# A change to a kernel

A Trainium2 kernel in Tile. Each change is traced through the code before it is run; then its result is given, and at the end why.

## The inputs

From the reference program:

~~~python
D_MODEL = 1024
BATCH = 1
SEQ = 256
DEPTH = 2
PLE_DIM = 256
MIX_WIDTH = D_MODEL
RET_HEAD_DIM = 128
RET_HEADS = (MIX_WIDTH // 2) // RET_HEAD_DIM
RET_WIDTH = RET_HEADS * RET_HEAD_DIM
MOBA_HEAD_DIM = 128
MOBA_HEADS = (MIX_WIDTH - RET_WIDTH) // MOBA_HEAD_DIM
MOBA_WIDTH = MOBA_HEADS * MOBA_HEAD_DIM
SPLIT_SIZES = [RET_WIDTH] * 4 + [MOBA_WIDTH] * 4
IN_WIDTH = sum(SPLIT_SIZES)
RET_CHUNK = 128
MOBA_BLOCK = 256
MOBA_TOPK = 3
MOBA_Q_CHUNK = 64
N_BUCKETS = 32
MAX_DISTANCE = 2048
ROPE_THETA = 10000.0
EPS = 1e-6
NEG_INF = -1e30
kernel_name = "hymba_retention_moba_hybrid"
_drawn_inputs = setup_inputs
def setup_inputs(seed: int = 0) -> dict:
    key = jax.random.key(seed)
    ks = jax.random.split(key, 12)
    f = jnp.float32
    nrm = jax.random.normal
    return {
        "x": nrm(ks[0], (BATCH, SEQ, D_MODEL), f),
        "p": nrm(ks[1], (DEPTH, BATCH, SEQ, PLE_DIM), f),
        "norm_g": 1.0 + 0.02 * nrm(ks[2], (DEPTH, D_MODEL), f),
        "w_in": nrm(ks[3], (DEPTH, D_MODEL, IN_WIDTH), f) * D_MODEL ** -0.5,
        "ret_norm_g": 1.0 + 0.02 * nrm(ks[4], (DEPTH, RET_WIDTH), f),
        "q_norm_g": 1.0 + 0.02 * nrm(ks[5], (DEPTH, MOBA_HEAD_DIM), f),
        "k_norm_g": 1.0 + 0.02 * nrm(ks[6], (DEPTH, MOBA_HEAD_DIM), f),
        "rel_bias": 0.5 * nrm(ks[7], (N_BUCKETS, MOBA_HEADS), f),
        "w_out": nrm(ks[8], (DEPTH, MIX_WIDTH, D_MODEL), f) * MIX_WIDTH ** -0.5,
        "w_ple": nrm(ks[9], (DEPTH, PLE_DIM, D_MODEL), f) * PLE_DIM ** -0.5,
        "ple_norm_g": 1.0 + 0.02 * nrm(ks[10], (DEPTH, D_MODEL), f),
        "w_ple_gate": nrm(ks[11], (DEPTH, D_MODEL, D_MODEL), f) * D_MODEL ** -0.5,
    }
def setup_inputs(seed=0):
    import zlib
    import numpy as np
    out = dict(_drawn_inputs(seed))
    spreads = {}
    factors = {'ret_norm_g': 5.927,
     'q_norm_g': 8.0,
     'k_norm_g': 8.0,
     'ple_norm_g': 4.621,
     'rel_bias': 5.015}
    for name, (base, spread) in spreads.items():
        noise = np.random.default_rng([zlib.crc32(name.encode()), seed]).standard_normal(out[name].shape)
        drawn = base * np.exp(spread * noise) if base else spread * noise
        out[name] = __import__('jax').numpy.asarray(drawn.astype(out[name].dtype))
    for name, factor in factors.items():
        out[name] = (out[name] * factor).astype(out[name].dtype)
    return out
~~~

## The kernel

This version passes the check below. Parts that the changes do not touch are left out, as marked.

~~~python
import collections
import math
from contextlib import ExitStack
import numpy as np
import concourse.bass as bass
import concourse.tile as tile
from concourse import mybir
from concourse._compat import with_exitstack
F32 = mybir.dt.float32
F32R = mybir.dt.float32r
U16 = mybir.dt.uint16
AF = mybir.ActivationFunctionType
ALU = mybir.AluOpType
AX = mybir.AxisListType
P = 128
D = 1024
S = 256
MT = S // P
KT = D // P
DEPTH = 2
H = 4
DH = 128
GW = 512
PLE = 256
N_BUCKETS = 32
MAX_DISTANCE = 2048
ROPE_THETA = 10000.0
EPS = 1e-6
NEG_INF = -1e30
RQ, RK, RV, RZ, MQ, MK, MV, MZ = range(8)
ORDER = (MQ, MK, RQ, RK, MZ, MV, RV, RZ)
WARM = 9
SPAN = 384
C_ROT = 0
C_DEC = MT * 2 * DH
C_END = C_DEC + H * 256
BLOCK = GW + S
Q_NG = 0
Q_RG = Q_NG + DEPTH * KT
Q_QG = Q_RG + DEPTH * H
Q_KG = Q_QG + DEPTH
Q_END = Q_KG + DEPTH
FIRST = 2 * S + Q_END
EARLY = {0: FIRST, "late": S, ("K", 0): GW, 1: BLOCK, ("K", 1): GW, **{k: BLOCK for k in range(2, KT)}}
PE, ACT, DVE, POOL, SP = range(5)
ROW = 0.227
LANES, LINE = 4, 4
TILE = 12 * ROW
HOP = 0.15
TURN = 0
AHEAD = 1.6
U_BUFS, W_BUFS, T_BUFS = 3, 2, 3
BUFS = dict(T=T_BUFS, V=1, G=1, PS=1)
S_BUFS, H_BUFS = 8, 5
LIFT = {("gen", 38): 4.0, ("rope", 3): -7.0, ("gen", 4): -4.0, ("gate", 1): 1.0, ("hr1", 3): 2.0}
class Chain:
    count = collections.Counter()
    def __init__(self, gen, key, at):
        self.gen, self.key, self.ready, self.done, self.on = gen, key, at, False, None
        self.name = gen.__name__, Chain.count[gen.__name__]
        Chain.count[gen.__name__] += 1
        self.next()
    def due(self):
        return (self.key() if callable(self.key) else self.key) + LIFT.get(self.name, 0.0)
    def next(self):
        try:
            self.want = next(self.gen)
        except StopIteration:
            self.want, self.done = None, True
class Mark:
    done, ready = False, 0.0
class Flow:
    def __init__(self, slots):
        self.clock = {PE: 0.0, ACT: 3.0, DVE: 1.0, POOL: 1.0, SP: 0.7}
        self.dma = 0.0
        self.live = []
        self.free_at = {k: [0.0] * n for k, n in slots.items()}
        self.lent, self.lending = [], False
        self.loaded, self.after_turn = 0.0, False
        self.end = 0.0
    def begin(self, gen, key, at=None):
        c = Chain(gen, key, self.clock[PE] + HOP if at is None else at)
        if not c.done:
            self.live.append(c)
        return c
    def reach(self, mark):
        mark.done, mark.ready = True, self.end
    def soon(self, slack):
        return self.clock[PE] + slack
    def can(self, c):
        eng, cost, take, after, mb = c.want
        r = c.ready if c.on in (None, eng) else c.ready + HOP
        for w in after:
            if not w.done:
                return None
            r = max(r, w.ready + HOP)
        for s in take:
            if not self.free_at[s]:
                return None
            r = max(r, min(self.free_at[s]))
        if mb is None:
            return r
        r = max(r, self.dma - self.backlog())
        if mb and callable(c.key) and r < c.due():
            for o in self.live:
                if o.want[0] == SP and o.want[4] == TURN:
                    t = self.can(o)
                    if t is not None and t < r + AHEAD:
                        r = max(r, t + 1.3)
        return r
    def backlog(self):
        return 9.0 if self.dma < 14 else 1.6 if self.dma < 60 else 0.7
    def pick(self):
# ... lines 114 to 119 left out
        for eng, cs in by.items():
            start = max(self.clock[eng], min(r for r, _ in cs))
            if best is None or start < best[0]:
                best = start, eng, cs
        if best is None:
            return None
        start, eng, cs = best
        return start, min((c for r, c in cs if r <= start), key=Chain.due)
    def lay(self, start, c):
        eng, cost, take, after, mb = c.want
        for s in take:
            t = min(self.free_at[s])
            self.free_at[s].remove(t)
            self.got = None
# ... lines 134 to 141 left out
        if mb is not None:
# ... lines 143 to 145 left out
            self.after_turn = not mb
            self.dma = max(self.dma, start + (1.3 if mb else 1.0)) + (rate * mb if mb else 1.4)
            c.ready = self.dma + (0.9 if mb else 0.65)
            if mb:
                self.loaded = start
            else:
                c.ready += 0.75 * max(0.0, self.loaded + 2.6 - start)
        c.next()
        if c.done:
            self.live.remove(c)
    def free(self, name, at=None):
        self.free_at[name].append(self.end if at is None else at)
    def lend(self, *names):
        t = self.end + 1e-6 * len(self.lent)
        for n in names:
            t = max(t, min(self.free_at[n]))
            self.free_at[n].remove(min(self.free_at[n]))
        self.back(names, t)
    def back(self, names, at):
        if names is None:
            self.free("w", at)
        elif self.lending:
            at += 1e-7
            self.free("w", at)
            self.lent.append((at, names))
        else:
            for n in names:
                self.free(n, at)
    def run(self):
        while (p := self.pick()) is not None and p[0] <= self.clock[PE]:
            self.lay(*p)
    def row(self, us):
        self.run()
        self.clock[PE] += us
    def force(self):
        p = self.pick()
        assert p is not None, [c.want for c in self.live]
        self.lay(*p)
    def need(self, c):
        while not c.done:
            self.force()
        self.clock[PE] = max(self.clock[PE], c.ready + HOP)
    def take(self, name):
        while not self.free_at[name]:
            self.force()
        t = min(self.free_at[name])
        self.free_at[name].remove(t)
        self.clock[PE] = max(self.clock[PE], t)
    def drain(self):
        while self.live:
            self.force()
def ask(eng, cost, take=(), after=(), mb=None):
    return eng, cost, take, after, mb
@with_exitstack
def tile_hybrid_trunk(ctx: ExitStack, tc: tile.TileContext, early, x, pT, ple_g, rel_bias,
                      w_in, w_out, w_ple, w_gate, consts, out):
    nc = tc.nc
    E_ = mybir.EngineType
    ctx.enter_context(tc.manual_schedule(engines={E_.PE, E_.SP, E_.Activation, E_.DVE, E_.Pool}))
    def pool(name, bufs, space=None):
        kw = {} if space is None else {"space": space}
        return ctx.enter_context(tc.tile_pool(name=name, bufs=bufs, **kw))
# ... lines 208 to 226 left out
    def small(n, name):
        return sm.tile([P, n], F32, name=name)
    par = cp.tile([P, Q_END], F32, name="par")
    warm = small(1, "warm")
    nc.vector.memset(warm, 0.0)
    nc.scalar.activation(warm, warm, AF.Tanh)
    ones = nc.const_aps.tensor(1.0, (P, GW), mybir.dt.bfloat16)
    ps0 = mix_p.tile([P, GW], F32, name="mix")
    for i in range(WARM):
        nc.tensor.matmul(ps0, ones[:, :P], ones, start=True, stop=True)
    flow.clock[PE] = 4.3
    x_t = xp.tile([P, MT, D], F32, name="x_t")
    cst = cp.tile([P, C_END], F32, name="cst")
    neghalf = cq.tile([P, 8], F32, name="neghalf")
    nc.vector.memset(neghalf, -0.5)
    rb = cr.tile([H, N_BUCKETS], F32, name="rb")
    cq.tile([P, 16], F32, name="gap")
    cs.tile([P, 48], F32, name="gap")
    ct.tile([P, 48], F32, name="gap")
    nc.scalar.dma_start(rb, rel_bias)
    qkg = cq.tile([P, DEPTH], F32, name="qkg")
    rot = cst[:, C_ROT:C_DEC].rearrange("p (m t d) -> p m t d", m=MT, t=2)
    dec = cst[:, C_DEC:C_END].rearrange("p (h n) -> p h n", h=H)
    tbias = cp.tile([P, H, S], F32, name="tb")
    def load(dst, src, mb, after=()):
        def gen():
            yield ask(SP, 0.45, after=after, mb=mb)
            nc.sync.dma_start(dst(), src())
            yield ask(SP, 0.0)
        return gen()
    class Stage:
        all, skip = [], 0
        def __init__(self, src):
            self.names = [None, None]
            self.i = len(Stage.all)
            Stage.all.append(self)
            self.parts = [None, None]
            self.chains = [None, None]
            self.src = src
            self.lead = [9.3] * 2
            if src is not None:
                for c in range(self.skip, 2):
                    self.chains[c] = flow.begin(self.gen(c), lambda c=c: due(2 * self.i + c) - self.lead[c], 0.0)
        def gen(self, c):
            yield ask(SP, 0.42, take=("wst",), mb=0.5)
            s = wst_p.tile([P, 2, GW], F32, name="wst")
# ... lines 273 to 276 left out
            if names == ("K2",):
                both = big.tile([P, 2, 2, GW], F32R, name="K2", bufs=1)
                hi, lo = both[:, 0], both[:, 1]
            else:
                hi, lo = (big.tile([P, 2, GW], F32R, name=n, bufs=BUFS[n]) for n in names) if names else (
                    wh_p.tile([P, 2, GW], F32R, name="wh"), wl_p.tile([P, 2, GW], F32R, name="wl"))
# ... lines 283 to 288 left out
        def part(self, c):
            now[0] = max(now[0], 2 * self.i + c)
            flow.need(self.chains[c])
            return self.parts[c]
        def free(self, c):
            flow.back(self.names[c], flow.clock[PE])
    now = [0]
    def due(i):
        return flow.clock[PE] + (i - now[0]) * TILE
    class Parts:
        def __init__(self):
            self.both = act_p.tile([P, KT, 2, S], F32R, name="a")
            self.hi, self.lo = self.both[:, :, 0], self.both[:, :, 1]
            self.made = {}
        def of(self, m, k):
            return (v[:, k, m * P:(m + 1) * P] for v in (self.hi, self.lo))
        def need(self, m, k):
            if (m, k) in self.made:
                flow.need(self.made.pop((m, k)))
    def columns(w, sl):
        t0, t1 = sl.start // P, sl.stop // P
        return bass.AP(tensor=w.tensor, offset=w.offset + (LANES - 1 - t0) * LINE,
                       ap=[w.ap[0], [-LINE, t1 - t0], [LANES * LINE, P // LINE], [1, LINE]])
    def lanes(w):
        return columns(w, slice(0, GW))
    def line_half(w, c0):
        return bass.AP(tensor=w.tensor, offset=w.offset + c0 + (LANES - 1) * LINE,
                       ap=[w.ap[0], [-LINE, LANES], [LANES * LINE, S // LANES // LINE], [1, LINE]])
    def mm3(ps, a, m, k, stage, kk, start, stop, cols=slice(0, GW)):
        a.need(m, k)
        wh, wl = stage.part(kk // 2)[kk % 2]
        ah, al = a.of(m, k)
        flow.row(3 * ROW * (cols.stop - cols.start) / GW)
        wh, wl = (lanes(w) if cols.stop - cols.start == GW else line_half(w, cols.start) for w in (wh, wl))
        nc.tensor.matmul(ps, ah, wh, start=start, stop=False)
        nc.tensor.matmul(ps, ah, wl, start=False, stop=False)
        nc.tensor.matmul(ps, al, wh, start=False, stop=stop)
    def bank(pool, name):
        flow.take(name)
        return pool.tile([P, GW], F32, name=name)
    groups = []
    def tick():
        while groups:
            conds, fn, banks, margin = groups[0]
            cs = [c for f in conds for c in f()]
            if any(c is None for c in cs) or not all(c.done and c.ready + margin <= flow.clock[PE] for c in cs):
                return
            if sum(t + (0 if conds else margin) <= flow.clock[PE] for t in flow.free_at["mix"]) < banks:
                return
            groups.pop(0)
            fn()
    def force_groups():
        while groups:
            conds, fn, *_ = groups.pop(0)
            for f in conds:
                for c in f():
                    flow.need(c)
            fn()
    a0 = Parts()
    gains = {}
    def early_block(key):
        at = sum(EARLY[k] for k in list(EARLY)[:list(EARLY).index(key)])
        return early[:, at:at + EARLY[key]]
    def first_block(k, home, at):
# ... lines 353 to 362 left out
        if k % 2 == 0:
            firsts["w"] = wh_p.tile([P, 2, GW], F32R, name="wh"), wl_p.tile([P, 2, GW], F32R, name="wl")
# ... lines 365 to 372 left out
        if k < 3:
            yield ask(DVE, 0.35)
            nc.vector.tensor_scalar(a0.hi[:, k], src, g, None, op0=ALU.mult)
        else:
            yield ask(ACT, 0.45)
            nc.scalar.activation(a0.hi[:, k], src, AF.Copy, scale=g)
        firsts[k, "a"] = flow.begin(first_input(k, src, g), k - (19.6 if k else 19.9), flow.end)
    def late_columns(home):
        w = home[:, :2 * FIRST].rearrange("p (t n) -> p t n", t=2)[:, :, :S]
        yield ask(SP, 0.43, mb=S / 2048)
        nc.sync.dma_start(w[:, 1], early_block("late"))
        w = w.rearrange("p t (l n) -> p t l n", n=2 * LINE)
        yield ask(ACT, 0.36)
        hi, lo = firsts["split"]
        nc.scalar.copy(hi[:, 1], w[:, 1])
        firsts[0, "lo"] = flow.begin(first_low(0, w, hi, lo), -19.7, flow.end + HOP)
    def key_block(k):
        yield ask(SP, 0.43, take=() if k else ("wst",), mb=0.25)
        if not k:
            firsts["K"] = wst_p.tile([P, 2, GW], F32, name="wst")
# ... lines 393 to 395 left out
        if not k:
            firsts["Kw"] = wh_p.tile([P, 2, GW], F32R, name="wh"), wl_p.tile([P, 2, GW], F32R, name="wl")
# ... lines 398 to 404 left out
    def key_half(src, hi, lo):
        yield ask(DVE, 0.35)
        nc.vector.tensor_copy(hi[:, S:], src[:, S:])
        firsts["K", 0, "lo"] = flow.begin(key_low(0, src, hi, lo), -19.6, flow.end + HOP)
    def key_low(k, src, hi, lo):
        yield ask(DVE, 0.605)
        nc.vector.tensor_tensor(lo, src, hi.bitcast(F32), op=ALU.subtract)
        if k:
            flow.free("wst")
    def first_done(k):
        firsts["left", k] = firsts.get(("left", k), 2) - 1
        if k >= 4 and not firsts["left", k]:
            flow.free("wst")
    def first_low(k, w, hi, lo):
        yield ask(DVE, 0.605)
        nc.vector.tensor_tensor(lo, w, hi.bitcast(F32), op=ALU.subtract)
        first_done(k)
    def first_input(k, src, g):
        yield ask(DVE, 0.4)
        nc.vector.scalar_tensor_tensor(a0.lo[:, k], src, g, a0.hi[:, k].bitcast(F32),
                                       op0=ALU.mult, op1=ALU.subtract)
        first_done(k)
    firsts = {}
    class FirstStage(Stage):
        def __init__(self, src, skip):
            self.skip = skip
            super().__init__(src)
    def first_rows(k, ps, start, stop, key=()):
        now[0] = max(now[0], k // 2 + (k > 1))
        flow.need(firsts[key + (k,)])
        wh, wl = firsts[key + (k, "w")]
# ... lines 436 to 450 left out
    def first_blocks():
        home, at = act_p.tile([P, KT, 2, S], F32, name="a").rearrange("p k t s -> p (k t s)"), 0
        for k in range(KT):
            if k >= 4:
                flow.take("wst")
                home, at = wst_p.tile([P, 2, GW], F32, name="wst").rearrange("p k n -> p (k n)"), 0
            firsts[k,] = flow.begin(first_block(k, home, at), k - 20.0, 0.0)
            if k == 0:
                firsts["late"] = flow.begin(late_columns(home), -19.95, 0.0)
            if k < 2:
                firsts["K", k] = flow.begin(key_block(k), k - 19.5, 0.0)
            at += BLOCK if k else 2 * FIRST
    first_blocks()
    S_IN, S_OUT, S_PLE, S_GATE = {}, {}, {}, {}
    PF, PH, GB = {}, {}, {}
# ... lines 466 to 479 left out
    L_X = flow.begin(load(lambda: x_t, lambda: x, 1.0), 20.2, 0.0)
    bd = dram.tile([H, SPAN], F32, name="bd")
    bt = tbias.rearrange("p h s -> p (h s)")[:H, :SPAN]
    def bias():
        yield ask(POOL, 0.5)
# ... lines 485 to 487 left out
        nc.gpsimd.tensor_copy(bt[:, P - 1:P - 1 + exact], rb[:, :exact])
        for b in range(exact, max(runs) + 1):
            i, n = runs.index(b), runs.count(b)
            nc.gpsimd.tensor_copy(bt[:, P - 1 + i:P - 1 + i + n], rb[:, b:b + 1].to_broadcast([H, n]))
# ... lines 492 to 496 left out
        shifts = bass.AP(tensor=bd.tensor, offset=bd.offset, ap=[[1, P], [SPAN, H], [1, S]])
        nc.sync.dma_start(tbias, shifts)
        yield ask(SP, 0.0)
    L_B = flow.begin(bias(), 44.7, 3.0)
    L_ROT = flow.begin(load(lambda: cst[:, :C_DEC], lambda: consts[:, :C_DEC], 0.25), 22.9, 0.0)
    L_DEC = flow.begin(load(lambda: cst[:, C_DEC:], lambda: consts[:, C_DEC:], 0.5), 75.0, 60.0)
    def halves(src, name):
        yield ask(ACT, 0.95, take=("u16",))
        u = tok_p.tile([P, 2, GW], U16, name="u16", bufs=U_BUFS)
        nc.scalar.copy(u, src.bitcast(U16).rearrange("p (n t) -> p t n", t=2))
        if name:
            flow.free(name)
        return u
    def turned(u, raw, take=()):
        yield ask(SP, 1.25, take=("w16",), mb=TURN)
        w = tok_p.tile([P, 2, 4, P], U16, name="w16", bufs=W_BUFS)
        nc.sync.dma_start(w.rearrange("p t h k -> p (t h) k"), u.rearrange("p t n -> p (t n)"),
                          transpose=True)
        dst = None
        for t in range(2):
# ... lines 517 to 523 left out
    def to_parts(a, m, k0, u, g=None):
        box = []
        def raw():
            box.append(tmp_p.tile([P, GW], F32, name="tmp"))
            return box[0].bitcast(U16).rearrange("p (j k t) -> p t j k", j=4, t=2)
        yield from turned(u, raw, ("tmp",))
        src = box[0].rearrange("p (k t) -> p k t", k=4)
        if g is not None:
            yield ask(DVE, 0.605)
            nc.vector.tensor_tensor(src, src, g[:, :, None].to_broadcast([P, 4, P]), op=ALU.mult)
        yield ask(ACT, 0.53)
        h = a.hi[:, k0:k0 + 4, m * P:(m + 1) * P]
# ... lines 536 to 539 left out
    def made(a, m, k0, c):
        for k in range(k0, k0 + 4):
            a.made[m, k] = c
        return c
    def rsqrt(dst, src, scale, us):
        n = src.shape[-1]
        t = small(8, "rs_t")
        yield ask(DVE, 0.1)
        nc.vector.tensor_scalar(t[:, :n], src, scale, EPS, op0=ALU.mult, op1=ALU.add)
        yield ask(POOL, us)
        nc.gpsimd.tensor_tensor(dst, t[:, :n], neghalf[:, :n], op=ALU.pow)
    def squares(srcs, t, bank=None):
        for j, s in enumerate(srcs):
            yield ask(ACT, 0.62, take=("tmp",))
            junk = tmp_p.tile([P, GW], F32, name="tmp")
            nc.scalar.activation(junk, s, AF.Square, accum_out=t[:, j:j + 1])
            flow.free("tmp")
    def summed(t):
        r = small(1, "ssq1")
        yield ask(DVE, 0.1)
        nc.vector.tensor_tensor(r, t[:, 0:1], t[:, 1:2], op=ALU.add)
        return r
    E, ST_X = {}, {}
    DONE = [[[Mark() for _ in range(2)] for _ in range(MT)] for _ in range(DEPTH)]
    def x_stats(l, m, after=()):
        t = small(2, "ssq")
        yield ask(ACT, 0.0, after=after)
        yield from squares([x_t[:, m, :GW], x_t[:, m, GW:]], t)
        ss = yield from summed(t)
        e = small(1, "epsx")
        yield ask(DVE, 0.1)
        nc.vector.tensor_scalar(e, ss, EPS / D, EPS * EPS, op0=ALU.mult, op1=ALU.add)
        ST_X[l, m, "e"] = e
        ST_X[l, m] = flow.begin(x_scale(l, m, ss), flow.soon(4 if l else 0.3), flow.end)
    def x_scale(l, m, ss):
        r, h, r2 = (small(1, n) for n in ("rstd", "hr", "rstd2"))
        yield from rsqrt(r, ss, 1.0 / D, 0.55)
        yield ask(DVE, 0.1)
        nc.vector.tensor_scalar(h, r, 0.5, None, op0=ALU.mult)
        yield ask(DVE, 0.1)
        nc.vector.tensor_tensor(r2, r, r, op=ALU.mult)
        ST_X[l, m, "v"] = r, h, r2
    def embed(l):
        ph, pl, c = PH[l]
        gb = GB[l]
        flow.need(c)
        E[l] = xp.tile([P, MT, D], F32, name="E")
        w = S_PLE[l]
        def scaled(m, ps):
            t = small(2, "ssq")
            yield from squares(ps, t)
            s = yield from summed(t)
            r, h = small(1, "er"), small(1, "her")
            yield from rsqrt(r, s, 1.0 / D, 0.55)
            yield ask(DVE, 0.1)
            nc.vector.tensor_scalar(h, r, 0.5, None, op0=ALU.mult)
            for n in range(2):
                sl = slice(n * GW, (n + 1) * GW)
                yield ask(DVE, 0.665, after=(L_GB[l],))
                nc.vector.scalar_tensor_tensor(E[l][:, m, sl], ps[n], h, gb[:, sl],
                                               op0=ALU.mult, op1=ALU.mult)
                flow.free("mix")
        for m in range(MT):
            ps = [bank(mix_p, "mix") for _ in range(2)]
            for n in range(2):
                for k, (wh, wl) in enumerate(w.part(n)):
                    ah, al = (v[:, k, m * P:(m + 1) * P] for v in (ph, pl))
                    flow.row(3 * ROW)
                    nc.tensor.matmul(ps[n], ah, lanes(wh), start=k == 0, stop=False)
                    nc.tensor.matmul(ps[n], ah, lanes(wl), start=False, stop=False)
                    nc.tensor.matmul(ps[n], al, lanes(wh), start=False, stop=k == 1)
                if m:
                    w.free(n)
                tick()
            ST_X[l, m, "E"] = flow.begin(scaled(m, ps), flow.soon(-6.6))
    L_PF, L_GB = {}, {}
    def load_p(l):
        if not l:
            PF["all"] = cp.tile([P, DEPTH, 2, S], F32, name="pf")
            L_PF["all"] = flow.begin(load(lambda: PF["all"], lambda: pT, 0.5), flow.soon(20))
        PF[l], L_PF[l] = PF["all"][:, l], L_PF["all"]
        GB[l] = cp.tile([P, D], F32, name="gb")
        L_GB[l] = flow.begin(load(lambda: GB[l], lambda: ple_g[l][None, :].to_broadcast([P, D]), 0.5),
                             flow.soon(25))
        ph = cp.tile([P, 2, S], F32R, name="ph")
        pl = cp.tile([P, 2, S], F32R, name="pl")
        def split():
            yield ask(ACT, 0.53, after=(L_PF[l],))
            nc.scalar.copy(ph, PF[l])
            yield ask(DVE, 0.605)
            nc.vector.tensor_tensor(pl, PF[l], ph.bitcast(F32), op=ALU.subtract)
        PH[l] = ph, pl, flow.begin(split(), flow.soon(60))
    def layer(l, aT):
        last = l == DEPTH - 1
        T, TC, V, G, VC, GC = {}, {}, {}, {}, {}, {}
        K2, Q2 = {}, {}
        VA = {g: Mark() for g in (MV, RV)}
        def stats(m):
            return ST_X[l, m, "v"]
        def need_stats(m):
            return (ST_X[l, m],)
        def to_heads(name, m, u, scale=None):
            def raw():
                if name not in T:
                    T[name] = big.tile([P, H, S], F32, name="T")
                return T[name].bitcast(U16).rearrange("p h (k t) -> p t h k", t=2)[:, :, :, m * P:(m + 1) * P]
            yield from turned(u, raw, () if m else ("T",))
            t = slice(m * P, (m + 1) * P)
            src = T[name][:, :, t]
            TC[name, m].key += 13.9 if name in (MQ, MK) else 12.7
            if name == MQ and not m:
                yield ask(ACT, 0.64)
                nc.scalar.activation(src, src, AF.Copy, scale=scale)
            elif name in (MK, RQ):
                yield ask(ACT, 0.53, take=() if m else ("K2",))
                if not m:
                    K2[name] = big.tile([P, 2, H, S], F32R, name="K2", bufs=1)
                hi, lo = (K2[name][:, i, :, t] for i in range(2))
                nc.scalar.copy(hi, src)
                yield ask(DVE, 0.605)
                nc.vector.tensor_tensor(lo, src, hi.bitcast(F32), op=ALU.subtract)
            elif (name, m) in ((MQ, 1), (RK, 0)):
                yield ask(ACT, 0.64, take=("Q2",))
                both = cs.tile([P, 2, H, P], F32R, name="Q2")
                hi, lo = Q2[name] = both[:, 0], both[:, 1]
                if scale is None:
                    nc.scalar.copy(hi, src)
                else:
                    nc.scalar.activation(hi, src, AF.Copy, scale=scale)
                yield ask(DVE, 0.605)
                if scale is None:
                    nc.vector.tensor_tensor(lo, src, hi.bitcast(F32), op=ALU.subtract)
                else:
                    nc.vector.scalar_tensor_tensor(lo, src, scale, hi.bitcast(F32), op0=ALU.mult, op1=ALU.subtract)
        def qk_norm(g, m, ps):
            ss = small(H, "qss")
            yield ask(ACT, 0.255, take=("tmp",))
            junk = tmp_p.tile([P, GW], F32, name="tmp")
            for h in range(H):
                if h:
                    yield ask(ACT, 0.255)
                sl = slice(h * DH, (h + 1) * DH)
                nc.scalar.activation(junk[:, sl], ps[:, sl], AF.Square, accum_out=ss[:, h:h + 1])
            flow.free("tmp")
            t, r = small(H, "qms"), small(H, "qr")
            yield ask(DVE, 0.14, after=(ST_X[l, m, 0],))
            nc.vector.tensor_scalar(t, ss, 1.0 / DH, ST_X[l, m, "e"], op0=ALU.mult, op1=ALU.add)
            yield ask(POOL, 1.0)
            nc.gpsimd.tensor_tensor(r, t, neghalf[:, :H], op=ALU.pow)
            yield ask(DVE, 0.605, take=("tok",))
            o = tok_p.tile([P, GW], F32, name="tok")
            nc.vector.tensor_tensor(o.rearrange("p (h d) -> p h d", h=H), ps.rearrange("p (h d) -> p h d", h=H),
                                    r[:, :, None].to_broadcast([P, H, DH]), op=ALU.mult)
            flow.free("acc")
            u = yield from halves(o, "tok")
            yield from to_heads(g, m, u, qkg[:, l:l + 1] if g == MQ else None)
        def rope(g, m, ps):
            src = ps.rearrange("p (h a d) -> p h a d", h=H, a=2)
            cos, sin = (rot[:, m, j].rearrange("p (a d) -> p a d", a=2)[:, None].to_broadcast([P, H, 2, DH // 2])
                        for j in range(2))
            yield ask(DVE, 0.605, take=("tmp", "tok"), after=(L_ROT,))
            t = tmp_p.tile([P, GW], F32, name="tmp")
            o = tok_p.tile([P, GW], F32, name="tok")
            tv, ov = (v.rearrange("p (h a d) -> p h a d", h=H, a=2) for v in (t, o))
            nc.vector.tensor_tensor(tv, src, cos, op=ALU.mult)
            yield ask(DVE, 0.605)
            nc.vector.tensor_tensor(ov, src[:, :, ::-1], sin, op=ALU.mult)
            flow.free("acc" if l or g == RK else "mix")
            TC[g, m].key += 20.1
            yield ask(DVE, 0.605)
            nc.vector.tensor_tensor(o, o, t, op=ALU.add)
            flow.free("tmp")
            u = yield from halves(o, "tok")
            yield from to_heads(g, m, u)
        def value(g, m, ps):
            yield ask(ACT, 0.585, take=() if m else ("V",), after=need_stats(m) + ((VA[g],) if m else ()))
            if not m:
                V[g] = big.tile([P, MT, GW], F32, name="V", bufs=1)
                flow.reach(VA[g])
            nc.scalar.activation(V[g][:, m], ps, AF.Copy, scale=stats(m)[0 if g == MV else 2])
            flow.free("acc")
        def gate(g, m, ps):
            yield ask(ACT, 0.59, take=("tmp",), after=need_stats(m))
            th = tmp_p.tile([P, GW], F32, name="tmp")
            nc.scalar.activation(th, ps, AF.Tanh, scale=stats(m)[1])
            yield ask(DVE, 0.605, take=() if m else ("G",))
            if not m:
                G[g] = big.tile([P, MT, GW], F32, name="G", bufs=1)
            nc.vector.scalar_tensor_tensor(G[g][:, m], th, 1.0, ps, op0=ALU.add, op1=ALU.mult)
            flow.free("acc")
            flow.free("tmp")
        def after_proj(g, m, ps):
            fn, slack = {MQ: (qk_norm, -1.0 if l else -5.8), MK: (qk_norm, -4.1 if l else 1.1), RQ: (rope, 8.2),
                         RK: (rope, 0), MZ: (gate, 2.6), MV: (value, 3.2), RV: (value, -4.2), RZ: (ret_gate, -6.2)}[g]
            c = flow.begin(fn(g, m, ps), flow.soon(slack))
            {MV: VC, RV: VC, MZ: GC, RZ: GC}.get(g, TC)[g, m] = c
            if g == RZ:
                YC[m, 0] = made(yT, m, 0, c)
        def project(gs, by_m=False, pre=None):
            ps = pre or {}
            for half in range(2):
                rows = [(k, g, m) for g in gs for k in range(2 if pre and not half else 0, 4) for m in range(MT)]
                if len(gs) > 1 or half and by_m:
                    rows.sort(key=lambda r: r[2])
                for i, (k, g, m) in enumerate(rows):
                    st = S_IN[l, g, half]
                    if half + k == 0:
                        ps[g, m] = bank(acc_p, "acc") if l or g != RQ else bank(mix_p, "mix")
                    mm3(ps[g, m], aT, m, half * 4 + k, st, k, half + k == 0, half == 1 and k == 3)
                    if m and k % 2:
                        st.free(k // 2)
                    if half and k == 3:
                        after_proj(g, m, ps[g, m])
                    if i % 2:
                        tick()
        DEN, PC, box = {}, {}, {}
        def probs(m, h0, per, ps):
            n = (m + 1) * P
            psv = ps.rearrange("p (h t) -> p h t", h=per)
            yield ask(DVE, 0.6, take=("tok",))
            s = tok_p.tile([P, GW], F32, name="tok")
            sv = s.rearrange("p (h t) -> p h t", h=per)
            nc.vector.tensor_tensor(sv, psv, tbias[:, h0:h0 + per, n - 1::-1], op=ALU.add)
            flow.free("mix")
            nm = small(H, "nm")
            yield ask(DVE, 0.6)
            nc.vector.tensor_reduce(nm[:, :per], sv, axis=AX.X, op=ALU.max, negate=True)
            for j in range(per):
                yield ask(ACT, 0.39 if per == 4 else 0.5)
                nc.scalar.activation(sv[:, j], sv[:, j], AF.Exp, bias=nm[:, j:j + 1],
                                     accum_out=DEN[m][:, h0 + j:h0 + j + 1])
            u = yield from halves(s, "tok")
            raw = box["PT"].bitcast(U16).rearrange("p h (k t) -> p t h k", t=2)
            yield from turned(u, lambda: raw[:, :, h0:h0 + per, m * P:m * P + n])
        def three(ps, w, x):
            for i, (a, b) in enumerate(((0, 0), (0, 1), (1, 0))):
                nc.tensor.matmul(ps, w[a], x[b], start=i == 0, stop=i == 2)
        def moba_scores():
            q, k = T[MQ], T[MK]
            flow.take("PS")
            box["PT"] = big.tile([P, H, S + P], F32, name="PS", bufs=1)
            for m in range(MT):
                DEN[m] = small(H, "den")
            for m, h0, per in ((0, 0, 4), (1, 0, 2), (1, 2, 2)):
                n = (m + 1) * P
                ps = bank(mix_p, "mix")
                psv = ps.rearrange("p (h t) -> p h t", h=per)
                for h in range(h0, h0 + per):
                    if m:
                        flow.row(0.342)
                        three(psv[:, h - h0], [v[:, h] for v in Q2[MQ]], [K2[MK][:, i, h] for i in range(2)])
                    else:
                        flow.row(0.22)
                        nc.tensor.matmul(psv[:, h], q[:, h, :P], k[:, h, :P], start=True, stop=True)
                PC[m, h0] = flow.begin(probs(m, h0, per, ps), flow.soon(-1.4))
            for n in ("T", "T", "K2", "Q2"):
                flow.free(n, flow.clock[PE])
        def pv(m, lhs, v):
            ps = bank(mix_p, "mix")
            for h in range(H):
                for b in range(m + 1):
                    flow.row(0.22)
                    nc.tensor.matmul(ps[:, h * DH:(h + 1) * DH], lhs(h, m, b),
                                     v[:, b, h * DH:(h + 1) * DH], start=b == 0, stop=b == m)
            return ps
        yT, YC = Parts(), {}
        def moba_y(m, ps):
            ri = small(H, "ri")
            yield ask(DVE, 0.1)
            nc.vector.reciprocal(ri, DEN[m])
            yield ask(DVE, 0.14)
            nc.vector.tensor_scalar(ri, ri, stats(m)[1], None, op0=ALU.mult)
            yield ask(DVE, 0.26, take=("tok",), after=(GC[MZ, m],))
            y = tok_p.tile([P, GW], F32, name="tok")
            for h in range(H):
                if h:
                    yield ask(DVE, 0.26)
                sl = slice(h * DH, (h + 1) * DH)
                nc.vector.scalar_tensor_tensor(y[:, sl], ps[:, sl], ri[:, h:h + 1], G[MZ][:, m, sl],
                                               op0=ALU.mult, op1=ALU.mult)
            flow.free("mix")
            if m:
                flow.free("G")
            u = yield from halves(y, "tok")
            yield from to_parts(yT, m, 4, u)
        def moba_out():
            for m in range(MT):
                ps = pv(m, lambda h, m, b: box["PT"][:, h, (m + b) * P:(m + b + 1) * P], V[MV])
                YC[m, 4] = made(yT, m, 4, flow.begin(moba_y(m, ps), flow.soon(3.1)))
            flow.free("PS", flow.clock[PE])
            flow.free("V", flow.clock[PE])
            ret_scores_own()
        SC, RO, RC = {}, {}, {}
        def decayed(h0, n, cols, ps):
            yield ask(DVE, 0.605, after=(L_DEC,))
            nc.vector.tensor_tensor(box["ST"][:, h0:h0 + n, cols], ps.rearrange("p (h t) -> p h t", h=n),
                                    dec[:, h0:h0 + n, :GW // n], op=ALU.mult)
            flow.free("mix")
        def ret_scores_own():
            q, k = T[RQ], T[RK]
            flow.take("PS")
            box["ST"] = big.tile([P, H, S + P], F32, name="PS", bufs=1)
            ps = bank(mix_p, "mix")
            for h in range(H):
                flow.row(0.22)
                nc.tensor.matmul(ps[:, h * P:(h + 1) * P], k[:, h, P:], q[:, h, P:], start=True, stop=True)
            SC["own"] = flow.begin(decayed(0, H, slice(S, S + P), ps), flow.soon(4.9))
            for n in ("T", "T"):
                flow.free(n, flow.clock[PE])
        def ret_scores():
            for h0 in range(0, H, 2):
                ps = bank(mix_p, "mix")
                for h in range(h0, h0 + 2):
                    flow.row(0.342)
                    three(ps[:, (h - h0) * S:(h - h0 + 1) * S], [v[:, h] for v in Q2[RK]],
                          [K2[RQ][:, i, h] for i in range(2)])
                SC[h0] = flow.begin(decayed(h0, 2, slice(0, S), ps), flow.soon(4.2))
            for n in ("K2", "Q2"):
                flow.free(n, flow.clock[PE])
        def ret_norm(m, ps):
            st = sm.tile([P, H, 6], F32, name="bst")
            mv = sm.tile([P, H, 2], F32, name="bmv")
            for h in range(H):
                yield ask(DVE, 0.2)
                nc.vector.bn_stats(st[:, h], ps[:, h * DH:(h + 1) * DH])
            for h in range(H):
                yield ask(DVE, 0.07)
                nc.vector.bn_aggr(mv[:, h], st[:, h])
            r, r2 = small(H, "ro"), small(H, "ro2")
            yield from rsqrt(r, mv[:, :, 1], stats(m)[2], 1.0)
            yield ask(DVE, 0.14)
            nc.vector.tensor_scalar(r2, r, stats(m)[2], 0.5, op0=ALU.mult, op1=ALU.mult)
            mr = small(H, "mr")
            yield ask(DVE, 0.15)
            nc.vector.scalar_tensor_tensor(mr, mv[:, :, 0], -1.0, r2, op0=ALU.mult, op1=ALU.mult)
            for h in range(H):
                sl = slice(h * DH, (h + 1) * DH)
                yield ask(ACT, 0.19, take=() if m or h else ("T",))
                if "all" not in RO:
                    RO["all"] = big.tile([P, H, S], F32, name="T").rearrange("p h s -> p (h s)")
                o = RO["all"][:, m * GW:(m + 1) * GW]
                nc.scalar.activation(o[:, sl], ps[:, sl], AF.Identity, bias=mr[:, h:h + 1], scale=r2[:, h:h + 1])
            flow.free("mix")
            RO[m] = o
        def ret_out():
            for m in range(MT):
                ps = pv(m, lambda h, m, b: box["ST"][:, h, S:] if b else box["ST"][:, h, m * P:(m + 1) * P], V[RV])
                RC[m] = flow.begin(ret_norm(m, ps), flow.soon(9.6))
            flow.free("PS", flow.clock[PE])
            flow.free("V", flow.clock[PE])
            flow.lending = True
            flow.lend("T", "T")
            flow.lend("V", "PS")
            flow.lend("K2")
        def ret_tanh(m, ps, mark):
            yield ask(ACT, 0.59, take=("tmp",), after=need_stats(m))
            mark.tile = tmp_p.tile([P, GW], F32, name="tmp")
            nc.scalar.activation(mark.tile, ps, AF.Tanh, scale=stats(m)[1])
            flow.reach(mark)
        def ret_gate(g, m, ps):
            th = Mark()
            flow.begin(ret_tanh(m, ps, th), flow.soon(1.4))
            while m not in RC:
                yield ask(DVE, 0.0)
            yield ask(DVE, 0.605, take=("tok",), after=(RC[m],))
            y = tok_p.tile([P, GW], F32, name="tok")
            nc.vector.tensor_tensor(y, RO[m], ps, op=ALU.mult)
            if m:
                flow.free("T")
                flow.lend("T", "G")
            yield ask(DVE, 0.605, after=(th,))
            nc.vector.scalar_tensor_tensor(y, th.tile, 1.0, y, op0=ALU.add, op1=ALU.mult)
            flow.free("acc")
            flow.free("tmp")
            u = yield from halves(y, "tok")
            yield from to_parts(yT, m, 0, u, par[:, Q_RG + l * H:Q_RG + (l + 1) * H])
        def both(d, *keys):
            return lambda: [d.get((g, m)) for g in keys for m in range(MT)]
        groups.append(([both(TC, MQ, MK), lambda: [L_B]], moba_scores, 3, 2.9))
        groups.append(([lambda: [PC.get(k) for k in ((0, 0), (1, 0), (1, 2))], both(VC, MV), both(TC, RQ, RK)],
                       moba_out, 3, 2.0))
        groups.append(([], ret_scores, 2, 2.2))
        groups.append(([lambda: [SC.get(h) for h in ("own", 0, 2)], both(VC, RV)], ret_out, 2, 0.3))
        for m in range(MT):
            ST_X[l, m, 0] = flow.begin(x_stats(l, m, DONE[l - 1][m] if l else (L_X,)), flow.soon(3 if l else 18.1))
        if l == 0:
            ps, pk = ([bank(acc_p, "acc") for _ in range(MT)] for _ in range(2))
            for k in range(KT):
                first_rows(k, ps, k == 0, k == KT - 1)
                if k < 2:
                    first_rows(k, pk, k == 0, False, ("K",))
                if k % 2:
                    S_IN[0, MQ, k // 4].free(k % 4 // 2)
                if k == 1:
                    S_IN[0, MK, 0].free(0)
            for m in range(MT):
                after_proj(MQ, m, ps[m])
            nc.gpsimd.tensor_scalar(qkg, par[:, Q_QG:Q_QG + DEPTH], DH ** -0.5, None, op0=ALU.mult)
            nc.gpsimd.tensor_tensor(qkg, qkg, par[:, Q_KG:Q_KG + DEPTH], op=ALU.mult)
            project((MK,), pre={(MK, m): pk[m] for m in range(MT)})
        else:
            project((MQ, MK))
        for g in ORDER[2:]:
            if g == MV:
                load_p(l)
            project((g,), by_m=g == RZ)
        force_groups()
        acc = [[None] * 2 for _ in range(MT)]
        for n in range(2):
            st = S_OUT[l, n, 1]
            for k, m in ((k0 + k, m) for k0 in (0, 2) for m in range(MT) for k in range(2)):
                if 1:
                    if not k:
                        acc[m][n] = bank(acc_p, "acc")
                    mm3(acc[m][n], yT, m, 4 + k, st, k, k == 0, False)
                if k % 2 and m:
                    st.free(k // 2)
        x1T = Parts()
        SQ = [small(2, "sq") for _ in range(MT)]
        def added(m, n, ps):
            xs = x_t[:, m, n * GW:(n + 1) * GW]
            yield ask(DVE, 0.605)
            nc.vector.tensor_tensor(xs, ps, xs, op=ALU.add)
            flow.free("acc")
            u = yield from halves(xs, None)
            flow.begin(squared(m, n, xs), flow.soon(3 + 2 * m), flow.end)
            yield from to_parts(x1T, m, n * 4, u)
        def squared(m, n, xs):
            yield from squares([xs], SQ[m][:, n:n + 1])
            flow.reach(SQD[m][n])
        SQD = [[Mark() for _ in range(2)] for _ in range(MT)]
        HR = {}
        def hr1(m):
            s = small(1, "ssq1")
            yield ask(DVE, 0.15, after=SQD[m])
            nc.vector.tensor_tensor(s, SQ[m][:, 0:1], SQ[m][:, 1:2], op=ALU.add)
            r, h = small(1, "r1"), small(1, "hr1")
            yield from rsqrt(r, s, 1.0 / D, 0.55)
            yield ask(DVE, 0.1)
            nc.vector.tensor_scalar(h, r, 0.5, None, op0=ALU.mult)
            HR[m, "v"] = h
        for m in range(MT):
# ... lines 982 to 992 left out
        def gated(ps, m, c0, width, n):
# ... lines 994 to 996 left out
            th = tmp_p.tile([P, GW], F32, name="tmp")[:, :width]
# ... lines 998 to 1003 left out
            yield ask(DVE, 0.06 + 0.55 * f, after=(ST_X[l, m, "E"],))
            nc.vector.scalar_tensor_tensor(th, th, 1.0, E[l][:, m, sl], op0=ALU.add, op1=ALU.mult)
            yield ask(DVE, 0.06 + 0.55 * f)
            nc.vector.tensor_tensor(x_t[:, m, sl], x_t[:, m, sl], th, op=ALU.add)
            flow.free("tmp")
            flow.reach(DONE[l][m][n])
# ... lines 1010 to 1056 left out
def _bucket(dist):
    exact = N_BUCKETS // 2
    if dist < exact:
        return dist
    return min(exact + int(math.log(dist / exact) / math.log(MAX_DISTANCE / exact) * (N_BUCKETS - exact)),
               N_BUCKETS - 1)
def kernel(**inputs):
# ... lines 1064 to 1068 left out
    def laned(w, runs=P // LINE):
        return w.reshape(*w.shape[:-1], -1, LANES, runs, LINE)[..., ::-1, :, :].swapaxes(-3, -2).reshape(w.shape)
    def rows(w, n, half, runs=P // LINE):
        L, K, N = w.shape
        t = laned(w, runs).reshape(L, half, K // P // half, P, N // n, n)
        return np.ascontiguousarray(t.transpose(0, 4, 1, 3, 2, 5))
    def cols(g):
        return g.reshape(-1, P).T
# ... lines 1077 to 1103 left out
    for name, v in arrays.items():
        v = np.ascontiguousarray(v)
        maps[f"in_{name}"] = v
        args.append(nc.dram_tensor(f"in_{name}", v.shape, mybir.dt.from_np(v.dtype), kind="ExternalInput").ap())
    args.append(nc.dram_tensor("out_0", (S, D), F32, kind="ExternalOutput").ap())
    with tile.TileContext(nc, schedule_with_timeline_sim=True) as tc:
        tile_hybrid_trunk(tc, *args)
    r = run(nc, [maps], core_ids=[0])
    return r.results[0]["out_0"].reshape(1, S, D)
~~~

## The check

Each version is built for the chip and then run in the instruction-level simulator with its race detector on. The run must end, and the outputs must be finite and agree with the reference within bounds. A version can fail by a data race, a semaphore race, a deadlock, NaN or inf, wrong values, a read of memory that it has not written, or a refusal by the build. The simulator fills memory that was never written with NaN and refuses most reads of bytes that still belong to an earlier tile. Tile gives a tile its slot at its first write; tiles of one tag take their slots in the order in which the code first writes them, while other ready work may be reordered; a deadlock over slots is found when the kernel is built.

## Change 1, to the kernel above

~~~diff
--- before.py
+++ after.py
@@ -764,6 +764,8 @@
             nm = small(H, "nm")
             yield ask(DVE, 0.6)
             nc.vector.tensor_reduce(nm[:, :per], sv, axis=AX.X, op=ALU.max, negate=True)
+            jk = small(H, "jk")
+            nc.vector.tensor_tensor_reduce(sv[:, 0, :4], sv[:, 0, :4], nm[:, 0:4], -1.0, 1e30, ALU.add, ALU.min, jk[:, 0:1])
             for j in range(per):
                 yield ask(ACT, 0.39 if per == 4 else 0.5)
                 nc.scalar.activation(sv[:, j], sv[:, j], AF.Exp, bias=nm[:, j:j + 1],
~~~

### Trace

1. The diff has one hunk, in `probs`, after the `tensor_reduce` that writes `nm[:, :per]`.
 - `jk = small(H, "jk")` adds a tag in pool `sm`, F32, shape [128, 4], 16 bytes of data per partition.
 - The new `tensor_tensor_reduce` has output `sv[:, 0, :4]`, inputs `sv[:, 0, :4]` and `nm[:, 0:4]`, scalars -1.0 and 1e30, ops add and min, and a reduced output `jk[:, 0:1]`.
 - No PSUM bank, semaphore, flow token or DMA is named.

2. The new tag `jk`: is its storage a problem? The body of `probs` runs three times per layer, six times over DEPTH = 2. `jk[:, 0:1]` is written by the new instruction and nothing reads it. A slot of a few bytes, even padded, is small growth. No reader holds a slot open, so no slot cycle comes from it. Closed by the lack of any later use of `jk`.

3. Operand legality: `sv` is a view of `s = tok_p.tile([P, GW], F32, name="tok")`, and `nm` and `jk` come from `small`, whose pool `sm` is also used by VectorE and ScalarE operands throughout. All are F32 and start at partition 0, so the two inputs share a quadrant and the hang that the Trainium skill describes for inputs in different quadrants does not arise. Input and output element counts match at 4 each. The output equals in0 exactly, element for element, so there is no partial overlap. The Trainium skill does not give the builder's argument order; the order written reads naturally as out, in0, in1, scale, scalar, op0, op1, accumulator.

4. Order with neighbours: before it on VectorE stand the add that writes `sv` and the reduce that writes `nm`. After it on ScalarE stands `activation(sv[:, j], sv[:, j], AF.Exp, bias=nm[:, j:j + 1], ...)`. A same-engine read after write needs a wait, and Tile tracks these operands by access and inserts it. The Exp with j = 0 reads `sv[:, 0]` after the new write, also a tracked dependency. No unordered pair appears.

5. Who writes `nm[:, 0:4]`? `moba_scores` iterates `for m, h0, per in ((0, 0, 4), (1, 0, 2), (1, 2, 2))`, and `nm` is a fresh tile on every call.
 - First trip, per = 4: `nm[:, :4]` is written, four columns, 16 bytes. The read of four columns is fully covered.
 - Second trip, m = 1, h0 = 0, per = 2: `sv` is [128, 2, 256], the reduce yields two values per partition, and `nm[:, :2]` is written. The read of `nm[:, 0:4]` also takes columns 2 and 3.
 - Third trip, h0 = 2, per = 2: the same, columns 2 and 3 have no writer.
 - Layer 1 repeats the three trips.

6. Could something else have written columns 2 and 3 under this name? The only other mention of `nm` is the bias read `nm[:, j:j + 1]` for j in range(per), so it touches columns 0 and 1 only. No memset exists on `nm`. In the original code the two spare columns were harmless because only `per` columns were read. Now they are read. Whether the slot is fresh or reused (the pool's bufs line is left out), the bytes are either unwritten fill or belong to an earlier `nm`. Both cases are the same kind of fault.

7. What would follow downstream if no check stopped the run: columns 2 and 3 of `sv[:, 0]` take the NaN fill, Exp spreads it into `DEN[m]` through `accum_out`, and `reciprocal(ri, DEN[m])` carries it to the output. The bad read precedes that spread.

8. Even on the first trip, is the arithmetic neutral? The output is not scratch: four real scores of head 0 become a scaled sum of score and `nm`, where `nm` is the negated row maximum. With scale -1.0 that gives maximum minus score, a nonnegative value, and Exp then adds `nm` as bias again. The first four key columns of head 0 get wrong probabilities. That would be wrong values, found only at the final comparison, after the read in step 5.

9. Forecast: the unwritten read of `nm[:, 2:4]` is certain on every schedule at the second call of `probs` in layer 0. NaN in the output, if no check stopped the run, and altered scores are later results of the same instruction. A refusal over the instruction's form stays possible but no printed line shows one. The read of memory that was never written is met first.

Verdict before the run: it reads memory that it has not written, or goes out of bounds (chance of passing: 3 in 100).

### Result

The version produced NaN or inf.

~~~text
NonfiniteError: dt.float32@tok_720_set:[[512, 128], [1, 128]]_acted has 66 nonfinite elements, 0.40283203125%
~~~

## Trying a fix

The message names the Exp output of a `tok` tile: 128 partitions by 128 columns, 66 of 16384 elements nonfinite. That width fits `sv[:, j]` at `per = 4`, the first trip, where `nm` is fully written. Step 8 has the overwrite but not the overflow: the added line replaces four scores of head 0. Column c becomes (score + `nm[:, c]`) * -1, the maximum of head c minus the score. Exp then adds `nm[:, 0:1]`, so large negative scores give positive exponents beyond float32, and scores masked with likely -1e30 certainly do. The repair must leave `sv` intact, so the elementwise result goes into `jk`. Step 5's fault still waits at `per = 2`: the inputs are cut to `per` columns.

~~~diff
--- before.py
+++ after.py
@@ -765,6 +765,6 @@
             yield ask(DVE, 0.6)
             nc.vector.tensor_reduce(nm[:, :per], sv, axis=AX.X, op=ALU.max, negate=True)
-            jk = small(H, "jk")
-            nc.vector.tensor_tensor_reduce(sv[:, 0, :4], sv[:, 0, :4], nm[:, 0:4], -1.0, 1e30, ALU.add, ALU.min, jk[:, 0:1])
+            jk = small(8, "jk")
+            nc.vector.tensor_tensor_reduce(jk[:, 4:4 + per], sv[:, 0, :per], nm[:, :per], -1.0, 1e30, ALU.add, ALU.min, jk[:, 0:1])
             for j in range(per):
                 yield ask(ACT, 0.39 if per == 4 else 0.5)
~~~

Exp again receives the original scores, and every `nm` column read has been written by the reduce. The outputs occupy disjoint columns of `jk`: 4 to 7 at most, and 0. Masked values stay near 1e30 in magnitude, which is finite. `jk`'s data grows from 16 to 32 bytes per partition, the width of `rs_t`, which the padding of SBUF slots to 32 bytes already covers, so space is no new risk. The unread `jk` already passed the build. Chance of passing: 90 in 100.

The patched version passed the check.

The run confirms that leaving `sv` unwritten and reading `:per` columns together suffice; the patched version was not run on a chip. It cures the overwrite. One run tested both parts, so neither is proven alone, and the unwritten read of `nm` never showed in a message. The patch gives up the in-place result and, at `per = 2`, two of the four columns. Nothing reads `jk`. The -1e30 mask is a guess at left-out lines.

## Why change 1 failed

The rule is arithmetic from the code: subtracting the maximum bounds Exp only if the score keeps its sign. Before the change each exponent was a score minus the maximum of its own row and head, so at most zero, and the weight of a strongly negative score went to 0. Nothing wrote `sv` between the reduce and the Exp. A chip would be harmed: the attention weights are wrong by the code's own arithmetic (not run).

The trace in hindsight. The failure was forecast, but by the wrong cause and the wrong kind: an unwritten read was ranked first. Step 8 found the deciding overwrite, then misjudged it. Its "a nonnegative value" is assured only for column 0, since `nm[:, 0:4]` pairs column c with head c's maximum. Its "found only at the final comparison" is false: Exp overflows in the first call. Step 9's "is met first" is false for the same reason, and so is its placing of the altered scores among the later results: they arise in the first call, before any unwritten column is read. Step 7's path is not what this message shows.

Steps 5 and 6 name a second real fault by the code, columns 2 and 3 of `nm` unwritten when `per = 2`. The check did not report it, and the patched version removes it by reading `:per`. Step 3's argument order was a guess.

To carry over. When an added instruction writes in place over scores that feed an Exp, put a strongly negative score through its scale and the bias for the first call, and check that the exponent stays bounded before ranking later faults.
